# Mamba mixer: re-paced woven gate matmuls on the tensor engine, with the fifth gate tile pair computed in the tail of the head loop

A Trainium2 kernel in raw Bass, reviewed for correctness before it was run.

## The reference

~~~python
import math
import jax
import jax.numpy as jnp
from jax import lax
import numpy as np
D_MODEL = 1024
BATCH = 1
SEQ = 256
DEPTH = 4
CHUNK = 64
N_MIXERS = 3
N_LAYERS_A = (DEPTH + 2) // 3
N_LAYERS_B = (DEPTH + 1) // 3
N_LAYERS_C = DEPTH // 3
RMS_EPS = 1e-6
N_MOD = 6
D_FF = -(-8 * D_MODEL // (3 * 256)) * 256
M_D_INNER = 2 * D_MODEL
M_HEAD_DIM = 64
M_HEADS = M_D_INNER // M_HEAD_DIM
M_GROUPS = 8
M_D_STATE = 128
M_D_CONV = 4
M_CONV_DIM = M_D_INNER + 2 * M_GROUPS * M_D_STATE
M_D_IN_PROJ = M_D_INNER + M_CONV_DIM + M_HEADS
R_HEAD_DIM = 64
R_HEADS = D_MODEL // R_HEAD_DIM
R_DECAY_LORA = max(32, int(round(1.8 * D_MODEL ** 0.5 / 32)) * 32)
R_AAA_LORA = max(32, int(round(1.8 * D_MODEL ** 0.5 / 32)) * 32)
R_GATE_LORA = max(32, int(round(0.6 * D_MODEL ** 0.8 / 32)) * 32)
R_GN_EPS = 64e-5
F_HEAD_DIM = 64
F_HEADS = D_MODEL // F_HEAD_DIM
Q_BLOCK = 128
kernel_name = 'hybrid_ssd_rwkv7_fox_adaln_trunk'
def rms_norm(x, w, eps=RMS_EPS):
    xf = x.astype(jnp.float32)
    y = xf * lax.rsqrt(jnp.mean(xf * xf, axis=-1, keepdims=True) + eps)
    return (y * w.astype(jnp.float32)).astype(x.dtype)
def causal_depthwise_conv(u, w, b):
    k = w.shape[0]
    out = lax.conv_general_dilated(
        u, w[:, None, :], window_strides=(1,), padding=[(k - 1, 0)],
        dimension_numbers=('NWC', 'WIO', 'NWC'), feature_group_count=u.shape[-1])
    return out + b
def segsum(a):
    t = a.shape[-1]
    a_rep = jnp.broadcast_to(a[..., None], a.shape + (t,))
    a_rep = jnp.where(jnp.tril(jnp.ones((t, t), bool), -1), a_rep, 0.0)
    ss = jnp.cumsum(a_rep, axis=-2)
    return jnp.where(jnp.tril(jnp.ones((t, t), bool)), ss, -jnp.inf)
def ssd_chunked(x, dt, A, Bm, Cm):
    b, s, h, p = x.shape
    g, n = Bm.shape[-2:]
    j = h // g
    nc = s // CHUNK
    xd = (x.astype(jnp.float32) * dt[..., None]).reshape(b, nc, CHUNK, g, j, p)
    a = (dt * A).reshape(b, nc, CHUNK, g, j).transpose(0, 3, 4, 1, 2)
    Bc = Bm.astype(jnp.float32).reshape(b, nc, CHUNK, g, n)
    Cc = Cm.astype(jnp.float32).reshape(b, nc, CHUNK, g, n)
    a_cs = jnp.cumsum(a, axis=-1)
    Lmat = jnp.exp(segsum(a))
    scores = jnp.einsum('bclgn,bcmgn->bgclm', Cc, Bc)
    y_diag = jnp.einsum('bgclm,bgjclm,bcmgjp->bclgjp', scores, Lmat, xd)
    decay_states = jnp.exp(a_cs[..., -1:] - a_cs)
    states = jnp.einsum('bclgn,bgjcl,bclgjp->bcgjpn', Bc, decay_states, xd)
    chunk_decay = jnp.exp(a_cs[..., -1])
    def step(carry, inp):
        st, dec = inp
        return carry * dec[..., None, None] + st, carry
    init = jnp.zeros((b, g, j, p, n), jnp.float32)
    _, prev = lax.scan(step, init, (jnp.moveaxis(states, 1, 0), jnp.moveaxis(chunk_decay, -1, 0)))
    prev = jnp.moveaxis(prev, 0, 1)
    y_off = jnp.einsum('bclgn,bcgjpn,bgjcl->bclgjp', Cc, prev, jnp.exp(a_cs))
    return (y_diag + y_off).reshape(b, s, h, p).astype(x.dtype)
def mamba2_mixer(h, in_w, conv_w, conv_b, dt_bias, A_log, d_skip, norm_w, out_w):
    b, s, _ = h.shape
    zxbcdt = h @ in_w
    z, xbc, dt = jnp.split(zxbcdt, [M_D_INNER, M_D_INNER + M_CONV_DIM], axis=-1)
    xbc = jax.nn.silu(causal_depthwise_conv(xbc, conv_w, conv_b))
    xs, Bm, Cm = jnp.split(xbc, [M_D_INNER, M_D_INNER + M_GROUPS * M_D_STATE], axis=-1)
    xs = xs.reshape(b, s, M_HEADS, M_HEAD_DIM)
    Bm = Bm.reshape(b, s, M_GROUPS, M_D_STATE)
    Cm = Cm.reshape(b, s, M_GROUPS, M_D_STATE)
    dt = jax.nn.softplus((dt + dt_bias).astype(jnp.float32))
    A = -jnp.exp(A_log.astype(jnp.float32))
    y = ssd_chunked(xs, dt, A, Bm, Cm) + xs * d_skip[:, None]
    yg = (y.reshape(b, s, M_D_INNER) * jax.nn.silu(z)).reshape(b, s, M_GROUPS, -1)
    yg = rms_norm(yg, norm_w.reshape(M_GROUPS, -1)).reshape(b, s, M_D_INNER)
    return yg @ out_w
def rwkv7_mixer(h, mix, w_rkv, w0, w1, w2, a0, a1, a2, g1, g2, k_k, k_a, r_k, lnx_w, lnx_b, out_w):
    b, s, d = h.shape
    f32 = jnp.float32
    dx = jnp.pad(h, ((0, 0), (1, 0), (0, 0)))[:, :-1] - h
    xs = h[None] + dx[None] * mix[:, None, None, :]
    r, k, v = jnp.einsum('nbsd,nde->nbse', xs[:3], w_rkv)
    w_log = -jax.nn.softplus(-(w0 + jnp.tanh(xs[3] @ w1) @ w2)) - 0.5
    decay = jnp.exp(-jnp.exp(w_log.astype(f32)))
    a = jax.nn.sigmoid(a0 + (xs[4] @ a1) @ a2)
    g = jax.nn.sigmoid(xs[5] @ g1) @ g2
    def heads(t):
        return t.reshape(b, s, R_HEADS, R_HEAD_DIM).astype(f32)
    kk = heads(k * k_k)
    kk = kk / jnp.maximum(jnp.linalg.norm(kk, axis=-1, keepdims=True), 1e-12)
    k = k * (1 + (a - 1) * k_a)
    rh, kh, vh, ah, wh = heads(r), heads(k), heads(v), heads(a), heads(decay)
    def step(state, inp):
        r_t, w_t, k_t, v_t, kk_t, bb_t = inp
        sa = jnp.einsum('bhij,bhj->bhi', state, -kk_t)
        state = (state * w_t[:, :, None, :] + sa[..., None] * bb_t[:, :, None, :]
                 + v_t[..., None] * k_t[:, :, None, :])
        return state, jnp.einsum('bhij,bhj->bhi', state, r_t)
    tm = lambda t: jnp.moveaxis(t, 1, 0)
    s0 = jnp.zeros((b, R_HEADS, R_HEAD_DIM, R_HEAD_DIM), f32)
    _, y = lax.scan(step, s0, (tm(rh), tm(wh), tm(kh), tm(vh), tm(kk), tm(kk * ah)))
    y = jnp.moveaxis(y, 0, 1)
    mu = jnp.mean(y, axis=-1, keepdims=True)
    var = jnp.mean(jnp.square(y - mu), axis=-1, keepdims=True)
    y = ((y - mu) * lax.rsqrt(var + R_GN_EPS)).reshape(b, s, d) * lnx_w + lnx_b
    bonus = jnp.sum(rh * kh * r_k, axis=-1, keepdims=True) * vh
    y = (y + bonus.reshape(b, s, d)).astype(h.dtype)
    return (y * g) @ out_w
def fox_mixer(h, qkvf_w, fgate_b, q_norm_w, k_norm_w, out_w):
    b, s, d = h.shape
    proj = h @ qkvf_w
    q, k, v, f = jnp.split(proj, [d, 2 * d, 3 * d], axis=-1)
    q = rms_norm(q.reshape(b, s, F_HEADS, F_HEAD_DIM), q_norm_w).transpose(0, 2, 1, 3)
    k = rms_norm(k.reshape(b, s, F_HEADS, F_HEAD_DIM), k_norm_w).transpose(0, 2, 1, 3)
    v = v.reshape(b, s, F_HEADS, F_HEAD_DIM).transpose(0, 2, 1, 3)
    log_f = jax.nn.log_sigmoid((f + fgate_b).astype(jnp.float32))
    cum = jnp.cumsum(log_f, axis=1).transpose(0, 2, 1)
    scale = F_HEAD_DIM ** -0.5
    outs = []
    for qb in range(s // Q_BLOCK):
        q0 = qb * Q_BLOCK
        kend = q0 + Q_BLOCK
        logits = jnp.einsum('bhqd,bhkd->bhqk', q[:, :, q0:kend], k[:, :, :kend]).astype(jnp.float32) * scale
        logits = logits + cum[:, :, q0:kend, None] - cum[:, :, None, :kend]
        mask = (q0 + jnp.arange(Q_BLOCK))[:, None] >= jnp.arange(kend)[None, :]
        p = jax.nn.softmax(jnp.where(mask, logits, -jnp.inf), axis=-1)
        outs.append(jnp.einsum('bhqk,bhkd->bhqd', p.astype(v.dtype), v[:, :, :kend]))
    o = jnp.concatenate(outs, axis=2).transpose(0, 2, 1, 3).reshape(b, s, d)
    return o @ out_w
def swiglu_ffn(h, w1, w3, w2):
    return (jax.nn.silu(h @ w1) * (h @ w3)) @ w2
def setup_inputs(seed: int = 0) -> dict:
    key = jax.random.key(seed)
    keys = jax.random.split(key, 48)
    counter = [0]
    f32 = jnp.float32
    def nk():
        counter[0] += 1
        return keys[counter[0] - 1]
    def nrm(shape, scale):
        return jax.random.normal(nk(), shape, f32) * scale
    def unif(shape, lo, hi):
        return jax.random.uniform(nk(), shape, f32, lo, hi)
    D = D_MODEL
    na, nb, nc = N_LAYERS_A, N_LAYERS_B, N_LAYERS_C
    inv = lambda n: n ** -0.5
    x = nrm((BATCH, SEQ, D), 1.0)
    c = nrm((BATCH, D), 1.0)
    ada_w = nrm((DEPTH, D, N_MOD * D), 0.1 * inv(D))
    ada_b = nrm((DEPTH, N_MOD * D), 0.02)
    norm1_w = 1.0 + nrm((DEPTH, D), 0.02)
    norm2_w = 1.0 + nrm((DEPTH, D), 0.02)
    ffn_w1 = nrm((DEPTH, D, D_FF), inv(D))
    ffn_w3 = nrm((DEPTH, D, D_FF), inv(D))
    ffn_w2 = nrm((DEPTH, D_FF, D), inv(D_FF))
    m_in_w = nrm((na, D, M_D_IN_PROJ), inv(D))
    m_conv_w = nrm((na, M_D_CONV, M_CONV_DIM), inv(M_D_CONV))
    m_conv_b = nrm((na, M_CONV_DIM), 0.02)
    dt0 = jnp.exp(unif((na, M_HEADS), math.log(1e-3), math.log(1e-1)))
    m_dt_bias = dt0 + jnp.log(-jnp.expm1(-dt0))
    m_A_log = jnp.log(unif((na, M_HEADS), 1.0, 16.0))
    m_D = 1.0 + nrm((na, M_HEADS), 0.1)
    m_norm_w = 1.0 + nrm((na, M_D_INNER), 0.02)
    m_out_w = nrm((na, M_D_INNER, D), inv(M_D_INNER))
    r_mix = unif((nb, 6, D), 0.0, 1.0)
    r_w_rkv = nrm((nb, 3, D, D), inv(D))
    r_w0 = unif((nb, D), -6.0, 1.0)
    r_w1 = nrm((nb, D, R_DECAY_LORA), inv(D))
    r_w2 = nrm((nb, R_DECAY_LORA, D), 0.5 * inv(R_DECAY_LORA))
    r_a0 = nrm((nb, D), 0.1)
    r_a1 = nrm((nb, D, R_AAA_LORA), inv(D))
    r_a2 = nrm((nb, R_AAA_LORA, D), 0.5 * inv(R_AAA_LORA))
    r_g1 = nrm((nb, D, R_GATE_LORA), inv(D))
    r_g2 = nrm((nb, R_GATE_LORA, D), inv(R_GATE_LORA))
    r_k_k = 0.85 + nrm((nb, D), 0.02)
    r_k_a = 1.0 + nrm((nb, D), 0.02)
    r_r_k = nrm((nb, R_HEADS, R_HEAD_DIM), 0.1)
    r_lnx_w = 1.0 + nrm((nb, D), 0.02)
    r_lnx_b = nrm((nb, D), 0.02)
    r_out_w = nrm((nb, D, D), inv(D))
    f_qkvf_w = nrm((nc, D, 3 * D + F_HEADS), inv(D))
    f_fgate_b = unif((nc, F_HEADS), 1.0, 5.0)
    f_q_norm_w = 1.0 + nrm((nc, F_HEAD_DIM), 0.02)
    f_k_norm_w = 1.0 + nrm((nc, F_HEAD_DIM), 0.02)
    f_out_w = nrm((nc, D, D), inv(D))
    return {
        'x': x, 'c': c, 'ada_w': ada_w, 'ada_b': ada_b,
        'norm1_w': norm1_w, 'norm2_w': norm2_w,
        'ffn_w1': ffn_w1, 'ffn_w3': ffn_w3, 'ffn_w2': ffn_w2,
        'm_in_w': m_in_w, 'm_conv_w': m_conv_w, 'm_conv_b': m_conv_b,
        'm_dt_bias': m_dt_bias, 'm_A_log': m_A_log, 'm_D': m_D,
        'm_norm_w': m_norm_w, 'm_out_w': m_out_w,
        'r_mix': r_mix, 'r_w_rkv': r_w_rkv, 'r_w0': r_w0, 'r_w1': r_w1, 'r_w2': r_w2,
        'r_a0': r_a0, 'r_a1': r_a1, 'r_a2': r_a2, 'r_g1': r_g1, 'r_g2': r_g2,
        'r_k_k': r_k_k, 'r_k_a': r_k_a, 'r_r_k': r_r_k,
        'r_lnx_w': r_lnx_w, 'r_lnx_b': r_lnx_b, 'r_out_w': r_out_w,
        'f_qkvf_w': f_qkvf_w, 'f_fgate_b': f_fgate_b,
        'f_q_norm_w': f_q_norm_w, 'f_k_norm_w': f_k_norm_w, 'f_out_w': f_out_w,
    }
def reference(x, c, ada_w, ada_b, norm1_w, norm2_w, ffn_w1, ffn_w3, ffn_w2,
              m_in_w, m_conv_w, m_conv_b, m_dt_bias, m_A_log, m_D, m_norm_w, m_out_w,
              r_mix, r_w_rkv, r_w0, r_w1, r_w2, r_a0, r_a1, r_a2, r_g1, r_g2,
              r_k_k, r_k_a, r_r_k, r_lnx_w, r_lnx_b, r_out_w,
              f_qkvf_w, f_fgate_b, f_q_norm_w, f_k_norm_w, f_out_w):
    cond = jax.nn.silu(c)
    ia = ib = ic = 0
    for i in range(DEPTH):
        mod = (cond @ ada_w[i] + ada_b[i])[:, None, :]
        sh1, sc1, gt1, sh2, sc2, gt2 = jnp.split(mod, N_MOD, axis=-1)
        h = rms_norm(x, norm1_w[i]) * (1 + sc1) + sh1
        kind = i % N_MIXERS
        if kind == 0:
            y = mamba2_mixer(h, m_in_w[ia], m_conv_w[ia], m_conv_b[ia], m_dt_bias[ia],
                             m_A_log[ia], m_D[ia], m_norm_w[ia], m_out_w[ia])
            ia += 1
        elif kind == 1:
            y = rwkv7_mixer(h, r_mix[ib], r_w_rkv[ib], r_w0[ib], r_w1[ib], r_w2[ib],
                            r_a0[ib], r_a1[ib], r_a2[ib], r_g1[ib], r_g2[ib],
                            r_k_k[ib], r_k_a[ib], r_r_k[ib], r_lnx_w[ib], r_lnx_b[ib], r_out_w[ib])
            ib += 1
        else:
            y = fox_mixer(h, f_qkvf_w[ic], f_fgate_b[ic], f_q_norm_w[ic], f_k_norm_w[ic], f_out_w[ic])
            ic += 1
        x = x + (1 + gt1) * y
        h = rms_norm(x, norm2_w[i]) * (1 + sc2) + sh2
        x = x + (1 + gt2) * swiglu_ffn(h, ffn_w1[i], ffn_w3[i], ffn_w2[i])
    return x
_drawn_inputs = setup_inputs
def setup_inputs(seed=0):
    import zlib
    import numpy as np
    out = dict(_drawn_inputs(seed))
    spreads = {}
    factors = {'r_w1': 4.009,
     'r_w2': 4.121,
     'r_a0': 2.889,
     'r_k_k': 8.0,
     'r_k_a': 4.964,
     'r_lnx_w': 6.085,
     'r_lnx_b': 5.798,
     'f_q_norm_w': 8.0,
     'f_k_norm_w': 8.0}
    for name, (base, spread) in spreads.items():
        noise = np.random.default_rng([zlib.crc32(name.encode()), seed]).standard_normal(out[name].shape)
        drawn = base * np.exp(spread * noise) if base else spread * noise
        out[name] = jnp.asarray(drawn.astype(out[name].dtype))
    for name, factor in factors.items():
        out[name] = (out[name] * factor).astype(out[name].dtype)
    return out
~~~

## The kernel before

This version passed the check below.

Parts that the change does not touch are left out, as marked.

~~~python
from contextlib import ExitStack
import math
import numpy as np
import concourse.bass as bass
from concourse import mybir
ALU = mybir.AluOpType
ACT = mybir.ActivationFunctionType
AX = mybir.AxisListType
F32 = mybir.dt.float32
F32R = mybir.dt.float32r
P = 128
D = 1024
S = 256
DEPTH = 4
KD = D // P
TT = S // P
NB = 512
DFF = 2816
KF = DFF // P
M_IN = 2048
M_KT = M_IN // P
M_XBC = 4096
M_G = 8
M_H = 32
HD = 64
R_H = 16
LORA = 64
LORA_G = 160
CH = 64
NC = S // CH
EPS = 1e-6
R_GN_EPS = 64e-5
E_HALF = math.exp(-0.5)
UNIT = 1024
SLOT = 2 * UNIT
RING = 4
UNITS = 5
NADA = 24
EARLY = 4
WOVEN = 4
REFILL = (5, 9, 13, 17, 21, 26)
BEFORE_SUMS = max(EARLY + 1, WOVEN + 2)
MIXER_REDUCED = {8: 2, 10: 3, 13: 4}
NEG = -1e30
VECTORS = [("c", KD), ("norm1_w", 4 * KD), ("norm2_w", 4 * KD), ("m_conv_w", 256), ("m_conv_b", 64),
           ("m_norm_w", 32), ("r_mix", 48), ("r_w0", 8), ("r_a0", 8), ("r_k_k", 8), ("r_k_a", 8),
           ("r_r_k", 8), ("r_lnx_w", 8), ("r_lnx_b", 8), ("ada_b", 192)]
COL = {}
# ... lines 49 to 52 left out
NVEC = _at
NVT = -(-NVEC // P)
N_ROWS = 1
VEC_LAYOUT = {"c": "a d -> (a d)", "ada_b": "a d -> (a d)", "norm1_w": "a d -> (a d)", "norm2_w": "a d -> (a d)", "m_conv_w": "a b d -> (a b d)",
# ... lines 57 to 69 left out
def trunk(nc, t, out):
    with ExitStack() as ctx:
        def sb(name, shape):
            return ctx.enter_context(nc.sbuf_tensor(name, shape, F32))
        def sem(name):
            return ctx.enter_context(nc.semaphore(name))
        base = -(-nc.sbuf_base // 32) * 32
        ARENA = 25600
# ... lines 78 to 94 left out
        neg = sb("neg", [P, 384])
        sel = sb("sel", [P, M_H])
        ident_r = ctx.enter_context(nc.sbuf_tensor("ident_r", [P, P], F32R))
        neg_r = ctx.enter_context(nc.sbuf_tensor("neg_r", [P, P], F32R))
        sel_r = ctx.enter_context(nc.sbuf_tensor("sel_r", [P, M_H], F32R))
# ... lines 100 to 102 left out
        eye_c = sb("eye_c", [P, CH])
        wnar = sb("wnar", [P, KD, M_H])
        small = sb("small", [P, 8])
        epsc = sb("epsc", [P, 3])
        dskip = sb("dskip", [P, 2, M_KT])
        qkw = sb("qkw", [P, 2])
        nbias = sb("nbias", [P, M_H])
        rowb = sb("rowb", [P, 208])
        pend = sb("pend", [P, KD, NC])
        w_base = nc.sbuf_base
        assert w_base % 32 == 0
        w_hi = ctx.enter_context(nc.sbuf_tensor("w_hi", [P, UNITS, UNIT], F32R))
        w_lo = ctx.enter_context(nc.sbuf_tensor("w_lo", [P, UNITS, UNIT], F32R))
        assert nc.sbuf_base == w_base + 4 * 2 * UNITS * UNIT
        wn_hi = ctx.enter_context(nc.sbuf_tensor("wn_hi", [P, KD, M_H], F32R))
        wn_lo = ctx.enter_context(nc.sbuf_tensor("wn_lo", [P, KD, M_H], F32R))
# ... lines 119 to 128 left out
        psum_acc = [ctx.enter_context(nc.psum_tensor(f"psum_acc{i}", [P, NB], F32)) for i in range(4)]
        psum_act = [ctx.enter_context(nc.psum_tensor(f"psum_act{i}", [P, NB], F32)) for i in range(2)]
        psum_dve = [ctx.enter_context(nc.psum_tensor(f"psum_dve{i}", [P, NB], F32)) for i in range(2)]
        def carve(off, *dims):
# ... lines 133 to 135 left out
            if len(dims) == 2:
                v = v.rearrange("p (a b) -> p a b", a=dims[0])
            elif len(dims) == 3:
                v = v.rearrange("p (a b c) -> p a b c", a=dims[0], b=dims[1])
            elif len(dims) == 4:
                v = v.rearrange("p (a b c d) -> p a b c d", a=dims[0], b=dims[1], c=dims[2])
            return v
# ... lines 143 to 155 left out
        m_rows = part("m_rows", 18112, 384)
        m_narrow = carve(8192, S)[0:M_H, :]
        f_narrow = carve(10240, S)[0:M_H, :]
        zs = carve(15360, 2, NB)
        rsm = carve(16512, 2, S)
        dtv = carve(18560, 5, TT, M_H)
        fqk = carve(0, 2, KD, S)
        fv = carve(4096, TT, D)
# ... lines 164 to 175 left out
        NE = 2 * R_H
# ... lines 177 to 262 left out
        def load_ffn(l):
            pending = [(pl, 4 * m + k) for pl, m in ffn_parts(l) for k in range(4)]
            for i in range(KF // 2):
                for m, w in enumerate(("ffn_w1", "ffn_w3")):
                    load_cols(split, ("up", l, i, m), t[w][l], i * 256)
                    if pending and i and not (m and i % 4 == 3):
                        load_ada(*pending.pop(0))
            for i in range(KF // 2):
# ... lines 271 to 275 left out
        for l in range(DEPTH):
            if l % 3 == 0:
# ... lines 278 to 284 left out
                for i in range(8):
                    load_down(split, ("mout", o), t["m_out_w"][o], i)
                    if l == 0 and 3 <= i < 7:
                        load_ada(0, 13 + i)
            elif l % 3 == 1:
                for i in range(2):
                    load_cols(add, ("rkv", 1, i), t["r_w_rkv"][0, 1], i * 256)
# ... lines 292 to 335 left out
        def _(pe):
# ... lines 337 to 367 left out
            def close_aux(last):
                jobs["aux"] += 1
                last.then_inc(aux_full, 1)
                return jobs["aux"]
            def note(name):
                mark[name] = (jobs["act"], jobs["dve"])
            def read_out(who, n):
# ... lines 375 to 391 left out
            def freed(key, who):
                release[key_of[key]] = ({"act": act_full, "dve": dve_full}[who], jobs[who])
            def mm3(o, l, r, start=True, stop=True):
                mm(o, l[0], r[0], start, False)
                mm(o, l[0], r[1], False, False)
                return mm(o, l[1], r[0], False, stop)
            count = {"which": 0, "unit": 0, "unit_used": 0, "down": 0}
            def next_unit():
                u = count["unit"]
                count["unit"] += 1
                pe.wait_ge(split_ready, u + 1)
                return w_hi[:, u % UNITS, :], w_lo[:, u % UNITS, :]
            def unit_read(last):
                count["unit_used"] += 1
                last.then_inc(unit_used, 1)
                unit_release.append((unit_used, count["unit_used"]))
            def bank_read(who):
                unit_release.append(({"act": act_full, "dve": dve_full}[who], jobs[who]))
            def down(key, nk, rhs, between, ready=None):
# ... lines 411 to 416 left out
                for k in range(nk - 2):
                    if ready:
                        ready(k)
                    w = next_unit()
                    for f in range(KD):
                        o, fs = place(f)
                        start = k == 0 and f % 2 == 0
                        last = mm3(o, (w[0][:, fs], w[1][:, fs]), rhs(k), start, False)
                    unit_read(last)
                ends = nk - 2, nk - 1
                for k in ends:
                    if ready:
                        ready(k)
                w = [next_unit() for k in ends]
                unit_release.extend([(acc_full, 4 * d + 4)] * 2)
                for f in range(KD):
                    o, fs = place(f)
                    for k, stop in zip(range(2), (False, True)):
                        last = mm3(o, (w[k][0][:, fs], w[k][1][:, fs]), rhs(ends[k]), False, stop)
                    if f % 2:
                        last.then_inc(acc_full, 1)
                for j in range(4):
                    between(j)
            def h_parts(k, r=slice(0, S)):
                need = KD * (count.get("split norms", 0) - 1) + k + 1
                if need > count.get("h waited", 0):
# ... lines 443 to 445 left out
            def two_tiles(who):
                b = open_bank(who)
                for u in range(2):
                    w = [v.rearrange("p (k c) -> p k c", k=KD) for v in next_unit()]
                    for k in range(KD):
                        last = mm3(b[:, u * S:(u + 1) * S], (w[0][:, k, :], w[1][:, k, :]), h_parts(k), k == 0, k == KD - 1)
                    if u == 0:
                        unit_read(last)
                close_bank(who, last)
                bank_read(who)
            def h_high(k):
                need = KD * (count["split norms"] - 1) + k + 1
                pe.wait_ge(h_hi_ready, need)
                return h_hi2[count["which"]][:, k, :]
            def first_tiles(who, narrow=False, more=None):
                bn = None
                if narrow and who == "act":
                    if jobs["act"]:
                        pe.wait_ge(act_free, jobs["act"])
                    bn, b = psum_act[jobs["act"] % 2], psum_act[(jobs["act"] + 1) % 2]
                else:
                    if narrow:
                        bn = open_bank("act")
                    b, b2 = open_bank(who), open_bank(more) if more else None
                w = [[v.rearrange("p (k c) -> p k c", k=KD) for v in next_unit()] for u in range(2)]
                for k in range(KD):
                    h = h_high(k)
                    if narrow:
                        mm(bn[0:M_H, 0:S], wn_hi[:, k, :], h, k == 0, False)
                        mm(bn[0:M_H, 0:S], wn_lo[:, k, :], h, False, False)
                    for u in range(2):
                        o = b[:, u * S:(u + 1) * S]
                        mm(o, w[u][0][:, k, :], h, k == 0 and u == 0, False)
                        mm(o, w[u][1][:, k, :], h, False, False)
                if more:
                    w.append([v.rearrange("p (k c) -> p k c", k=KD) for v in next_unit()])
                    for k in range(KD):
                        mm(b2[:, 0:S], w[2][0][:, k, :], h_high(k), k == 0, False)
                        mm(b2[:, 0:S], w[2][1][:, k, :], h_high(k), False, False)
                for k in range(KD):
                    low = h_parts(k)[1]
                    if narrow:
                        last = mm(bn[0:M_H, 0:S], wn_hi[:, k, :], low, False, k == KD - 1)
                        if k == KD - 1:
                            close_bank("act", last)
                    for u in range(2):
                        last = mm(b[:, u * S:(u + 1) * S], w[u][0][:, k, :], low, False, k == KD - 1)
                        if k == KD - 1 and u == 0:
                            unit_read(last)
                close_bank(who, last)
                bank_read(who)
                if more:
                    for k in range(KD):
                        last = mm(b2[:, 0:S], w[2][0][:, k, :], h_parts(k)[1], False, k == KD - 1)
                    unit_read(last)
                    w = [v.rearrange("p (k c) -> p k c", k=KD) for v in next_unit()]
                    for k in range(KD):
                        last = mm3(b2[:, S:2 * S], (w[0][:, k, :], w[1][:, k, :]), h_parts(k), k == 0, k == KD - 1)
                    close_bank(more, last)
                    bank_read(more)
            def two_tiles_raw(key, who, src):
                n = arrive(pe, key)
# ... lines 508 to 557 left out
            def norm(l, which):
                bank = []
                def pair(j):
                    if not bank:
                        bank.append(open_bank("act"))
                    added = count["down"] and j < 2
                    if added:
                        pe.wait_ge(pair_added, 2 * (count["down"] - 1) + j + 1)
                    for k in (2 * j,) if added else (2 * j, 2 * j + 1):
                        if not added:
                            pe.wait_ge(nsq_ready, 5 * norms[0] + (j + 1 if j < 3 else k - 2))
                        last = mm(bank[0][:, 0:S], ones[:, :], nsq[:, k, :], k == 0, k == KD - 1)
                    if j < 3:
                        return
                    close_bank("act", last)
                    if l and which == 0:
                        reduce_part(l, 2)
                    if count["down"]:
# ... lines 576 to 591 left out
            def ffn(l):
                note(("ffn", l))
                for i in range(KF // 2):
                    if i == 0:
                        first_tiles("act", more="dve")
                    else:
                        two_tiles("act")
                        two_tiles("dve")
                reduced = dict(ffn_reduced(l))
                def ready(k):
                    reduced_at(k, reduced)
                    pe.wait_ge(g_split, KF // 2 * l + k // 2 + 1)
                down(("down2", l), KF, lambda k: (g_hi[:, k, :], g_lo[:, k, :]), norm(l + 1, 0) if l + 1 < DEPTH else x_out, ready)
            def mamba(o):
                pe.wait_ge(wn_split, 1 if o == 0 else 3)
                note(("conv", o))
                for i in range(16):
                    two_tiles("dve") if i else first_tiles("dve", narrow=True)
                    if i == 1:
                        narrow(m_narrow, jobs["act"], M_H)
                note(("xT", o))
                if count["down"]:
                    pe.wait_ge(acc_free, 4 * count["down"])
                place = {"step": 0}
                def weave(steps):
                    for at in range(place["step"], place["step"] + steps):
                        g, u, k = at // (2 * KD), at // KD % 2, at % KD
                        if k == 0:
                            place["w"] = [v.rearrange("p (k c) -> p k c", k=KD) for v in next_unit()]
                        w_h, w_l = place["w"]
                        last = mm3(psum_acc[g][:, u * S:(u + 1) * S], (w_h[:, k, :], w_l[:, k, :]), h_parts(k), k == 0, k == KD - 1)
                        if k == KD - 1 and u == 0:
                            unit_read(last)
                        elif k == KD - 1:
                            last.then_inc(woven_full, 1)
                            unit_release.append((woven_full, WOVEN * o + g + 1))
                    place["step"] += steps
                weave(12)
                pe.wait_ge(xbc_silu, 16 * o + 8)
                def score(g):
                    b = open_bank("act")
                    mm(b[:, 0:256], xbcT[:, 16 + g, 0:P], xbcT[:, 24 + g, :])
                    close_bank("act", mm(b[:, 256:384], xbcT[:, 16 + g, P:S], xbcT[:, 24 + g, P:S]))
                for j in range(8):
                    b = open_bank("dve")
                    for tt in range(TT):
                        for u in range(2):
                            last = tr(b[:, (2 * tt + u) * P:(2 * tt + u + 1) * P], xbcT[:, 2 * j + u, tt * P:(tt + 1) * P])
                    close_bank("dve", last)
                    if j == 1:
                        running_sums(dtv[:, 4], M_H, 1 if o == 0 else 3)
                        pe.wait_ge(xbc_silu, 16 * o + 16)
                    if j >= 2:
                        score(j - 2)
                    if j == 5:
                        rows_at = sum_rows(m_pieces, 1 + o * 2)
                    weave(2)
                for g in (6, 7):
                    score(g)
                    weave(2)
                note(("head", o))
                for h in range(M_H + 4):
                    if h < M_H:
                        if h == 0:
                            pe.wait_ge(selectors_ready, 3)
                            read_out("dve", rows_at)
                        b = open_bank("act")
                        this = sel_r[0:96, h:h + 1].broadcast_to([96, P])
                        mm(b[:, 0:384], this, m_rows[0:96, :], True, False)
                        close_bank("act", mm(on_diagonals(b), neg_r[:, :], repeated(ident_r), False, True))
                        weave(1)
                    if h >= 4 and h % 2 == 0:
                        p = (h - 4) // 2
                        pe.wait_ge(gmat_ready, M_H // 2 * o + p + 1)
                        b = open_bank("dve")
                        for tt in range(TT):
                            for q in range(2):
                                hh, oo = 2 * p + q, slice(HD * q, HD * q + HD)
                                last = mm(b[oo, tt * P:256], xd[:, tt, hh * HD:(hh + 1) * HD], dec[:, decay_place(hh), 256 * tt:256 + 128 * tt], tt == 0, tt == 1)
                        close_bank("dve", last)
                note(("z", o))
                def square_sums(g):
                    pe.wait_ge(sq_ready, M_G * o + g + 1)
                    b = open_bank("act")
                    mm(b[:, 0:256], ones[:, :], sqz[:, 2 * g, :], True, False)
                    close_bank("act", mm(b[:, 0:256], ones[:, :], sqz[:, 2 * g + 1, :], False, True))
                def normed(k):
                    if 1 <= k <= M_G - EARLY:
                        square_sums(EARLY + k - 1)
                    if o == 0:
                        reduced_at(k, {at: (0, m) for at, m in MIXER_REDUCED.items()})
                    pe.wait_ge(yn_ready, M_G * o + k // 2 + 1)
                for i in range(WOVEN, BEFORE_SUMS):
                    two_tiles("act")
                    note(("zdone", o, i))
                for g in range(EARLY):
                    square_sums(g)
                for i in range(BEFORE_SUMS, M_G):
                    two_tiles("act")
                    note(("zdone", o, i))
                pe.wait_ge(woven_read, WOVEN * (o + 1))
                down(("mout", o), M_KT, lambda k: (y_hi[:, k, :], y_lo[:, k, :]), norm(3 * o, 1), normed)
            def fox():
                pe.wait_ge(wn_split, 2)
                note("fox")
                def head_sums(j):
                    pe.wait_ge(f_sq, j + 1)
                    b = open_bank("dve")
                    close_bank("dve", mm(b[:, :], halves[:, :], fsq[:, j % 2, :]))
                for i in range(8):
                    if i == 0:
                        copied = jobs["act"] + 1
                        first_tiles("act", narrow=True)
                    else:
                        two_tiles("act")
                    if i == 1:
                        narrow(f_narrow, copied, R_H)
                    if i == 6:
                        running_sums(ffv[:, 3], R_H, 2)
                    if i:
                        head_sums(i - 1)
                head_sums(7)
                value_job = {}
                def value_steps(n0, n1):
                    if n0 == 0:
                        value_job["bank"] = open_bank("dve")
                        value_job["first"] = count["unit"] % UNITS
                        for u in range(2):
                            next_unit()
                    b, first = value_job["bank"], value_job["first"]
                    def unit_pair(w, k):
                        at = w[:, first, k * P:(k + 1) * P]
                        return bass.AP(w, at.offset, [[UNITS * UNIT, P], [((first + 1) % UNITS - first) * UNIT, 2], [1, P]])
                    for n in range(n0, n1):
                        tt, k = n // KD, n % KD
                        last = mm3(b[:, tt * 256:(tt + 1) * 256], h_parts(k, slice(tt * P, (tt + 1) * P)),
                                   (unit_pair(w_hi, k), unit_pair(w_lo, k)), k == 0, k == KD - 1)
                    if n1 == TT * KD:
                        close_bank("dve", last)
                        bank_read("dve")
                        bank_read("dve")
                for i in range(3):
                    value_steps(0, TT * KD)
                    if i == 0:
# ... lines 736 to 739 left out
                        rows_at = close_bank("act", last)
                note("foxhead")
                pe.wait_ge(f_qk, 8)
                pe.wait_ge(acc_free, 4 * count["down"])
# ... lines 744 to 789 left out
            def rwkv():
                note("rwkv")
                note("kproj")
                b, last = open_two("dve"), [None, None]
                w = [slot(arrive(pe, ("rkv", 1, i))).rearrange("p (k c) -> p k c", k=KD) for i in range(2)]
                for k in range(KD):
                    pe.wait_ge(xk_ready, k + 1)
                    for i in range(2):
                        for u in range(2):
                            last[i] = mm(b[i][:, u * S:(u + 1) * S], w[i][:, k, u * P:(u + 1) * P], r_xsB[:, k, :], k == 0 and u == 0, k == KD - 1)
                close_two("dve", *last)
                release[key_of["rkv", 1, 0]] = (dve_full, jobs["dve"] - 1)
# ... lines 802 to 844 left out
                pe.wait_ge(xs_ready, 4)
                note("rproj")
                two_tiles_raw(("rkv", 0, 0), "act", r_xsR)
                note("ksum")
                for j in range(4):
                    pe.wait_ge(r_a2p, j + 1)
# ... lines 851 to 880 left out
                def each(who, pair, lh, rh):
                    b, last = open_two(who), [None, None]
                    for turn in range(2):
                        for e in range(8):
                            for s in range(2):
                                pr = half(turn ^ s)
                                E = 8 * (2 * pair + s) + e
# ... lines 888 to 907 left out
                def product(lv, pair):
# ... lines 909 to 914 left out
                    for i in range(8):
                        for odd in range(2):
                            E = 16 * pair + 2 * i + odd
# ... lines 918 to 920 left out
                    for s in range(2):
                        b = open_bank("act")
                        for m in range(4):
                            E = 8 * (2 * pair + s) + 2 * m
# ... lines 925 to 945 left out
                def between_pairs(lv):
# ... lines 947 to 949 left out
                    if lv == 1:
                        values(1)
                    elif lv == 2:
                        values(3)
                    elif lv == 3:
                        turned(r_v)
                    elif lv == 5:
                        gate_pair(1)
                        turned(r_s)
                def behind_growth(lv):
                    if lv == 1:
                        values(2)
                    elif lv == 2:
                        turned(r_xsA)
                    elif lv == 3:
                        for j in range(4):
                            bonus(j)
                    elif lv == 4:
                        gate_pair(0)
                    else:
# ... lines 970 to 981 left out
                for lv in range(1, 6):
# ... lines 983 to 987 left out
                    behind_growth(lv)
                note("chunks")
                for pair in range(2):
                    pe.wait_ge(aux_free, grown[pair])
                    for hf, who in enumerate(("act", "dve")):
                        b, last = open_two(who), [None, None]
                        for turn in range(2):
                            for e in range(4):
                                for s in range(2):
                                    pr = half(turn ^ s)
                                    E = 8 * (2 * pair + s) + 4 * hf + e
# ... lines 999 to 1021 left out
                G, H = by_entry(r_GH[:, :, 0, :]), by_entry(r_GH[:, :, 1, :])
# ... lines 1023 to 1057 left out
                close_aux(outer((open_aux(),), (3,))[0])
                note("gn")
                read_out("dve", jobs["dve"])
                pe.wait_ge(aux_free, jobs["aux"])
# ... lines 1062 to 1106 left out
            for l in range(DEPTH):
                if l % 3 == 0:
                    mamba(l // 3)
                elif l % 3 == 1:
                    rwkv()
                else:
# ... lines 1113 to 1115 left out
        def _(dve):
            V = nc.vector
# ... lines 1118 to 1145 left out
            def adaln(l, i, first=0, count=4):
# ... lines 1147 to 1149 left out
                for quarter in range(first, first + count):
                    k, hf = divmod(quarter, 2)
                    if (k, hf) == (0, 1) and counts.get("ada_slot_used"):
                        dve.wait_ge(ada_used, counts["ada_slot_used"])
                    o = v[:, hf * NB:(hf + 1) * NB]
                    raw, scale = slot(n)[:, k * D + hf * NB:k * D + (hf + 1) * NB], col("c", 2 * k4 + k)
                    if k4 == 0 and k == 0:
                        ins = V.tensor_scalar(o, raw, scale, None, ALU.mult)
                    else:
                        ins = V.scalar_tensor_tensor(out=o, in0=raw, scalar=scale, in1=o, op0=ALU.mult, op1=ALU.add)
                    if quarter == 3:
                        tell(ins, ada_used, hold=False)
                    elif count < 4:
                        tell(ins)
                    else:
# ... lines 1165 to 1170 left out
            def stream(until):
                if not rwkv_done[0]:
                    until = min(until, before_rwkv)
                while at["load"] < len(loads):
                    n = at["load"]
                    if n in unit_of:
# ... lines 1177 to 1188 left out
                        release[n] = (split_ready, unit_of[n] + 2)
                    elif keys[n][0] == "ada":
                        if u_next(n) >= until:
                            return
# ... lines 1193 to 1205 left out
            def next_part():
                while at["load"] not in unit_of and keys[at["load"]][0] != "ada":
                    at["load"] += 1
                assert keys[at["load"]][0] == "ada", keys[at["load"]]
                adaln(*keys[at["load"]][1:])
                at["load"] += 1
            def u_next(n):
                while n < len(loads) and n not in unit_of:
                    n += 1
                return unit_of[n] if n in unit_of else n_units[0]
# ... lines 1216 to 1269 left out
            def residual(g, units):
                for j in range(4):
                    dve.wait_ge(acc_full, 4 * res[0] + j + 1)
                    for u in range(2):
                        k = 2 * j + u
                        tell(V.scalar_tensor_tensor(out=x[:, k, :], in0=psum_acc[j][:, u * S:(u + 1) * S], scalar=gate[:, g, k:k + 1],
                                                    in1=x[:, k, :], op0=ALU.mult, op1=ALU.add),
                             acc_free if u else seventh_ready if j == 3 else dve_step, hold=False)
                    if j in (1, 2) and res[0] + 1 < 2 * DEPTH:
                        k = 2 * j - 2
                        dve.wait_ge(nsq_ready, 5 * norms[0] + j)
# ... lines 1281 to 1283 left out
            def ffn(l):
# ... lines 1285 to 1298 left out
                if l in (1, 2):
                    split_narrow(l + 1, R_H if l == 1 else M_H)
                for k, part in ffn_reduced(l):
                    stream(first_unit("down2", l, 0) + k + 1 + UNITS)
# ... lines 1303 to 1305 left out
            def mamba(o):
# ... lines 1307 to 1312 left out
                for j in range(16):
# ... lines 1314 to 1316 left out
                    for tap in range(1, 4):
                        sft = 3 - (3 - tap)
                        for u in range(2):
                            c = 2 * j + u
                            w = col("m_conv_w", o * 128 + (3 - tap) * 32 + c)
                            ins = V.scalar_tensor_tensor(out=xbcT[:, c, sft:S], in0=b[:, u * S:(u + 1) * S - sft], scalar=w,
                                                         in1=xbcT[:, c, sft:S], op0=ALU.mult, op1=ALU.add)
                            give(ins) if (tap == 3 and u == 1) else tell(ins)
                if o == 0:
                    dve.wait_ge(qkw_landed, 16 * 4)
# ... lines 1327 to 1331 left out
                tell(V.scalar_tensor_tensor(out=dtv[:, 4], in0=dtv[:, 3], scalar=-1.0,
                                            in1=rowb[:, 64 + o * 32:96 + o * 32].unsqueeze(1).broadcast_to([P, TT, M_H]),
                                            op0=ALU.mult, op1=ALU.mult), a_ready)
                for j in range(8):
# ... lines 1336 to 1341 left out
                    if j == 1:
                        sum_pieces(dtv[:, 0], dtv[:, 2], m_pieces, M_H, (-1.0, 1.0), dtv[:, 1])
                    if j == 5:
                        sum_rows(m_rows)
                    if j == 4:
                        stream(f0 + 36)
                    if j >= 4 and o == 0:
                        quarters(1)
                    if j == 7:
                        stream(f0 + 37)
                a0 = mark[("head", o)][0]
                def pair_out(p):
                    b = take()
                    give(V.scalar_tensor_tensor(out=xbcT[:, p, :], in0=xbcT[:, p, :], scalar=dskip[:, o, p:p + 1],
                                                in1=b[:, 0:256], op0=ALU.mult, op1=ALU.add))
                for h in range(0, M_H, 2):
                    if h >= 4:
                        pair_out((h - 4) // 2)
                    dve.wait_ge(act_free, a0 + h + 2)
                    v = dec[:, decay_place(h):decay_place(h) + 2, :]
                    tell(V.tensor_tensor(v, v, scT[:, h // 4, :].unsqueeze(1).broadcast_to([P, 2, 384]), ALU.mult), gmat_ready)
                    if o == 0 and h % 8 != 4:
                        quarters(2 if h % 8 == 6 else 1)
                    for r in REFILL:
                        if r in (h, h + 1):
                            stream(f0 + 32 + UNITS + 1 + REFILL.index(r))
                    if o == 0 and h % 8 == 4:
                        quarters(1)
                pair_out(14)
                pair_out(15)
                def gated(g):
                    stream(f0 + 32 + 2 * g + UNITS)
                    if g < WOVEN:
                        dve.wait_ge(woven_read, WOVEN * o + g + 1)
                    else:
                        dve.wait_ge(act_free, mark[("zdone", o, g)][0])
                    tell(V.tensor_tensor(flat(xbcT[:, 2 * g:2 * g + 2, :]), flat(xbcT[:, 2 * g:2 * g + 2, :]), zs[:, g % 2, :], ALU.mult), yz_ready)
                def normed(g):
# ... lines 1380 to 1387 left out
                m0 = first_unit("mout", o, 0)
                for g in range(BEFORE_SUMS):
                    gated(g)
                for g in range(BEFORE_SUMS - EARLY):
                    normed(g)
                for g in range(BEFORE_SUMS, M_G):
                    normed(g - EARLY)
                    gated(g)
# ... lines 1396 to 1459 left out
            def rwkv():
# ... lines 1461 to 1531 left out
                def both(pair, near, near_mask, far):
                    for i in range(2):
                        for q in range(2):
                            b = take_aux()[:, :].rearrange("p (e a d) -> p e a d", e=4, a=2)
                            E = slice(8 * (2 * pair + q) + 4 * i, 8 * (2 * pair + q) + 4 * i + 4)
# ... lines 1537 to 1551 left out
                def between_pairs(lv):
                    if lv == 2:
                        tell(V.tensor_tensor(flat(r_a), flat(r_raw), flat(r_k), ALU.mult))
                        tell(V.tensor_tensor(flat(r_k), flat(r_k), flat(r_E), ALU.mult))
                        tell(V.tensor_tensor(r_a[:, :, :], r_a[:, :, :], wide("r_r_k", 0), ALU.mult), r_v2p)
                    elif lv in (3, 4):
                        both(lv - 3, r_before, before_c[:, :], r_upto)
                def gated_bonus(j):
# ... lines 1560 to 1648 left out
            for i in range(8):
                next_part()
                if i == 3:
                    split_narrow(1, M_H)
                if i == 6:
                    dve.wait_ge(vcol_ready, 1)
# ... lines 1655 to 1658 left out
            for l in range(DEPTH):
# ... lines 1660 to 1662 left out
                if l % 3 == 0:
                    mamba(l // 3)
                elif l % 3 == 1:
                    rwkv()
                else:
# ... lines 1668 to 1676 left out
        def _(act):
            A = nc.scalar.activation
# ... lines 1679 to 1772 left out
            def mamba(o):
# ... lines 1774 to 1776 left out
                if o == 0:
                    act.wait_ge(nbias_landed, 32)
                give(A(m_narrow, b[0:M_H, 0:S], ACT.Identity, bias=nbias[0:M_H, o:o + 1]))
                def time_steps():
                    log1p_exp(dtv, M_H)
                    if o == 0:
                        act.wait_ge(row_landed, 16 * N_ROWS)
# ... lines 1784 to 1812 left out
                for g in range(M_G):
                    b = take()
                    give(A(scT[:, g, :], b[:, 0:384], ACT.Copy))
                for h in range(M_H):
                    b = take()
                    if h == 0:
                        act.wait_ge(pieces_ready, 1 + o * 2)
                    if h >= 6 and h % 2 == 0:
                        act.wait_ge(dve_full, mark[("head", o)][1] + (h - 6) // 2 + 1)
                    tell(A(dec[:, decay_place(h), 0:256], b[:, 0:256], ACT.Exp, bias=dtv[:, 1, 0, h:h + 1]))
# ... lines 1823 to 1825 left out
                def gated(g):
                    stream(f0 + 32 + 2 * g + UNITS)
                    if g == 0:
                        act.wait_ge(dve_full, mark[("head", o)][1] + M_H // 2 - 1)
                    if g >= 2:
                        act.wait_ge(yz_ready, M_G * o + g - 1)
                    if g < WOVEN:
                        act.wait_ge(woven_full, WOVEN * o + g + 1)
                        tell(A(zs[:, g % 2, :], psum_acc[g][:, :], ACT.Silu), woven_read)
                    else:
# ... lines 1836 to 1846 left out
                m0 = first_unit("mout", o, 0)
                for g in range(BEFORE_SUMS):
                    gated(g)
                    if g:
                        squares(g - 1)
                log_exp_table()
                for g in range(EARLY):
                    inv_rms(g)
                squares(BEFORE_SUMS - 1)
                for g in range(BEFORE_SUMS, M_G):
                    gated(g)
                    squares(g)
# ... lines 1859 to 1920 left out
            def rwkv():
# ... lines 1922 to 1975 left out
                def key_tokens():
                    for j in range(4):
                        b = take()
                        for q in range(2):
                            E = 16 * (j // 2) + 8 * q + 4 * (j % 2)
# ... lines 1981 to 1990 left out
                for lv in range(1, 6):
                    inverse_turned(0)
                    if lv == 1:
                        features(r_v, 1)
                    elif lv == 2:
                        features(r_v, 3)
                    elif lv == 3:
# ... lines 1998 to 2104 left out
        def _(pool):
            G = nc.gpsimd
# ... lines 2107 to 2180 left out
_OUTS = [((1, S, D), 'float32')]
def kernel(**inputs):
# ... lines 2183 to 2188 left out
    for name in inputs:
        a = _np.ascontiguousarray(inputs[name])
        arrays[f"in_{name}_dram"] = a
        args[name] = nc.dram_tensor(f"in_{name}_dram", a.shape, _mybir.dt.from_np(a.dtype), kind="ExternalInput").ap()
    outs = []
    for i, (shape, dtype) in enumerate(_OUTS):
        dt = _mybir.dt.from_np(_np.dtype(dtype))
        outs.append(nc.dram_tensor(f"out_{i}_dram", shape, dt, kind="ExternalOutput").ap())
# ... lines 2197 to 2200 left out
~~~

## The change

The tensor-engine program of the Mamba mixer spreads the matmuls of the first four gate tile pairs between transposes, scores and heads. The change moves four of these steps forward, to where the engine waits for the convolution's SiLU and the running sums, so that the woven work ends at head 27 instead of head 31. The fifth gate tile pair is then started in the last head iterations, which have no decay matmul of their own, and finished straight after the loop. The aim is to fill idle tensor-engine time there without changing the arithmetic or the order of bank jobs.

~~~diff
--- before.py
+++ after.py
@@ -638,19 +638,36 @@
                         for u in range(2):
                             last = tr(b[:, (2 * tt + u) * P:(2 * tt + u + 1) * P], xbcT[:, 2 * j + u, tt * P:(tt + 1) * P])
                     close_bank("dve", last)
                     if j == 1:
+                        weave(2)
                         running_sums(dtv[:, 4], M_H, 1 if o == 0 else 3)
                         pe.wait_ge(xbc_silu, 16 * o + 16)
                     if j >= 2:
                         score(j - 2)
                     if j == 5:
                         rows_at = sum_rows(m_pieces, 1 + o * 2)
-                    weave(2)
+                    weave(2 if j else 4)
                 for g in (6, 7):
                     score(g)
                     weave(2)
                 note(("head", o))
+                first_gate = {"step": 0}
+                def gate_steps(steps):
+                    for at in range(first_gate["step"], first_gate["step"] + steps):
+                        u, k = at // KD, at % KD
+                        if at == 0:
+                            first_gate["bank"] = open_bank("act")
+                        if k == 0:
+                            first_gate["w"] = [v.rearrange("p (k c) -> p k c", k=KD) for v in next_unit()]
+                        w_h, w_l = first_gate["w"]
+                        last = mm3(first_gate["bank"][:, u * S:(u + 1) * S], (w_h[:, k, :], w_l[:, k, :]), h_parts(k), k == 0, k == KD - 1)
+                        if k == KD - 1 and u == 0:
+                            unit_read(last)
+                        elif k == KD - 1:
+                            close_bank("act", last)
+                            bank_read("act")
+                    first_gate["step"] += steps
                 for h in range(M_H + 4):
                     if h < M_H:
                         if h == 0:
                             pe.wait_ge(selectors_ready, 3)
@@ -658,11 +675,14 @@
                         b = open_bank("act")
                         this = sel_r[0:96, h:h + 1].broadcast_to([96, P])
                         mm(b[:, 0:384], this, m_rows[0:96, :], True, False)
                         close_bank("act", mm(on_diagonals(b), neg_r[:, :], repeated(ident_r), False, True))
-                        weave(1)
+                        if h < M_H - 4:
+                            weave(1)
                     if h >= 4 and h % 2 == 0:
                         p = (h - 4) // 2
+                        if h >= M_H:
+                            gate_steps(4 if h == M_H else 3)
                         pe.wait_ge(gmat_ready, M_H // 2 * o + p + 1)
                         b = open_bank("dve")
                         for tt in range(TT):
                             for q in range(2):
@@ -680,9 +700,11 @@
                         square_sums(EARLY + k - 1)
                     if o == 0:
                         reduced_at(k, {at: (0, m) for at, m in MIXER_REDUCED.items()})
                     pe.wait_ge(yn_ready, M_G * o + k // 2 + 1)
-                for i in range(WOVEN, BEFORE_SUMS):
+                gate_steps(2 * KD - first_gate["step"])
+                note(("zdone", o, WOVEN))
+                for i in range(WOVEN + 1, BEFORE_SUMS):
                     two_tiles("act")
                     note(("zdone", o, i))
                 for g in range(EARLY):
                     square_sums(g)
~~~

## The check

The check is the build for the chip, then a run in the instruction-level simulator with its race detector on. The run must end, and the outputs must be finite and agree with the reference within bounds. The ways it can end:

A. it passes
B. a data race: two accesses to the same memory (SBUF, PSUM or DRAM) that nothing orders, a PSUM bank conflict among them
C. a semaphore race: a wait that different increments can meet, or an increment or clear that is not ordered with a wait and can change what the wait sees
D. deadlock or hang: instructions wait on each other for ever, whether the build finds the cycle, the simulator stops, or the run times out
E. NaN or inf turns up in an output or on the way
F. wrong values: finite, but they differ from the reference by more than the check allows
G. a read of memory that was never written or still holds another tile's data, or an access out of bounds
H. the build refuses the kernel: no space, an operand or instruction that the hardware rules do not allow, or a check of the builder such as low-precision accumulation
I. the chip stops the program with an error

## The review, before the run

**Step totals.** There are WOVEN · 2 · KD = 64 woven steps.
- Before: 12 + 8·2 + 2·2 + 32 = 64.
- After: 12, then 4 at j=0, 2+2 at j=1, 12 for j=2..7, 4 for g=6,7, and 28 heads. That is 64 again.
- The new gate takes 4 at h=32, 3 at h=34, then `2 * KD - first_gate["step"]` = 9. That is 16, as in `two_tiles`.

**Act banks.** `gate_steps` opens its act bank at h=32, when the `h < M_H` branch no longer opens any. The gate is still the act job after head 31, so ACT's job order, bank parity and `("zdone", o, WOVEN)` are unchanged. The second `start=True` in that bank comes after the first half is complete, as in `two_tiles`. Safe.

**Unit releases.** `unit_read` for the first unit and `bank_read("act")` after `close_bank` append in unit order. Safe.

**Arithmetic.** Operands, shapes and dtypes are those of `two_tiles`. No numerical risk.

**Units against the refill schedule.** This is the place to distrust. `next_unit` blocks on `pe.wait_ge(split_ready, u + 1)`. The splits are issued at fixed points of the DVE program, and the diff leaves those points and `REFILL` alone. The convolution uses units f0..f0+31, so woven step s needs unit f0+32+s//8.

- Unit f0+34 moves from j=2 to j=1. By the ring formula it should have been split during the convolution; those lines are hidden.
- Unit f0+35 moves from j=6 to j=4. DVE runs `stream(f0 + 36)` in its j=4 trip. That trip needs PE's bank j=4, which is closed before the weave. Fine.
- Unit f0+36 moves from h=0 to g=6. `stream(f0 + 37)` at DVE j=7 needs bank 7, already closed. Fine.
- Unit f0+37 is needed at step 40. Head h formerly ran step 32+h, so it was wanted at h=8. Head h now runs step 36+h, so it is wanted at **h=4**.

DVE splits f0+37 through `stream(f0 + 32 + UNITS + 1 + REFILL.index(r))` with r=5, which gives until = f0+38. The limit reads as exclusive, from `if u_next(n) >= until: return`. Since r=5 lies in (4, 5), the call sits at the end of DVE's h=4 trip. Two waits stand before it:

1. `pair_out(0)` takes the DVE bank of pair 0. PE fills that bank in trip h=4, after `weave(1)`.
2. `dve.wait_ge(act_free, a0 + h + 2)` wants a0+6, so ACT must have finished head 5. PE has closed only heads 0..4 when it stops in the h=4 weave.

So PE waits for `split_ready` of f0+37. DVE waits for PE's pair 0 bank and, through ACT, for head 5. Both follow PE's wait in program order. If ACT also refills at `REFILL` heads (its lines are hidden), it would likewise need head 5. The ring slot is no obstacle, since unit f0+32 was released in `weave(12)`; only the place of the `stream` call is wrong. The old code had slack: PE reached h=8 before needing this unit, while the refill needed PE only up to head 5.

The later refills have no such cycle. Unit f0+38 is wanted at h=12 and refilled in DVE trip h=8, which needs only head 9. Unit f0+39 is wanted at h=20 and refilled in trip h=12. Units f0+40 and f0+41 are refilled in trips h=16 and h=20, before the new gate uses them.

The remaining doubt is hidden code: the body of `stream`, the definition of `f0`, and any other earlier `stream` call. A hidden earlier call reaching f0+38 would make the visible `stream(f0 + 37)` at j=7 pointless, so it is unlikely.

Least trusted place: `weave(1)` at h=4 against REFILL[0] = 5, in the first Mamba layer.

Chances: A 7%, B 1%, C 1%, D 88%, E 0.5%, F 1%, G 1%, H 0.5%, I 0%.

Forecast: D

## The result

The version deadlocked.

~~~text
DeadlockException: Deadlock detected!
simulate(): machine quiescent with 14 timeline(s) still parked — deadlock:
  core 0 I-1257: parked on DeviceAcquire { device: Engine { engine: PE, component: WAIT_STAGE }, role: OTHER, parts: DeviceParts { mask: 65535, mode: 0 } }
  core 0 I-1257: parked on SemWait { wait: SyncWait { sync_type: semaphore, id: 120, ant_name: Some("unit_split_ready"), wait_mode: sem_ge_imm, wait_value: Some(38), wait_reg: None }, receive_overhead_ns: 29 }
  core 0 I-1258: parked on DeviceAcquire { device: Engine { engine: PE, component: WAIT_STAGE }, role: OTHER, parts: DeviceParts { mask: 65535, mode: 0 } }
  core 0 I-1259: parked on DeviceAcquire { device: Engine { engine: PE, component: WAIT_STAGE }, role: OTHER, parts: DeviceParts { mask: 65535, mode: 0 } }
  core 0 I-1261: parked on DeviceAcquire { device: Engine { engine: PE, component: WAIT_STAGE }, role: OTHER, parts: DeviceParts { mask: 65535, mode: 0 } }
  core 0 I-15210: parked on SemWait { wait: SyncWait { sync_type: semaphore, id: 102, ant_name: Some("dve_bank_full"), wait_mode: sem_ge_imm, wait_value: Some(29), wait_reg: None }, receive_overhead_ns: 7 }
  core 0 I-15212: parked on DeviceAcquire { device: Engine { engine: DVE, component: WAIT_STAGE }, role: OTHER, parts: DeviceParts { mask: 65535, mode: 0 } }
  core 0 I-19336: parked on SemWait { wait: SyncWait { sync_type: semaphore, id: 100, ant_name: Some("act_bank_full"), wait_mode: sem_ge_imm, wait_value: Some(28), wait_reg: None }, receive_overhead_ns: 8 }
  core 0 I-19338: parked on DeviceAcquire { device: Engine { engine: Activation, component: WAIT_STAGE }, role: OTHER, parts: DeviceParts { mask: 65535, mode: 0 } }
  core 0 I-19340: parked on DeviceAcquire { device: Engine { engine: Activation, component: WAIT_STAGE }, role: OTHER, parts: DeviceParts { mask: 65535, mode: 0 } }
  core 0 I-22733: parked on SemWait { wait: SyncWait { sync_type: semaphore, id: 109, ant_name: Some("acc_free"), wait_mode: sem_ge_imm, wait_value: Some(4), wait_reg: None }, receive_overhead_ns: 8 }
  core 0 I-22802: parked on SemWait { wait: SyncWait { sync_type: semaphore, id: 120, ant_name: Some("unit_split_ready"), wait_mode: sem_ge_imm, wait_value: Some(38), wait_reg: None }, receive_overhead_ns: 0 }
  Core 0: PE waits for DVE, DVE waits for PE.
  Core 0: PE is stuck at I-1257 (Matmult, kernel.py:382): unit_split_ready (Sem120) is 37 and must be >= 38. DVE I-15216 (TensorTensor, kernel.py:1209) would add 1, but comes 4 instructions after I-15210, where DVE is stuck; 394 more instructions would add to it.
[cut]
~~~

## The repair

A later version passed the same check. Against the failing version:

~~~diff
--- before.py
+++ after.py
@@ -32,19 +32,19 @@
 R_GN_EPS = 64e-5
 E_HALF = math.exp(-0.5)
 UNIT = 1024
 SLOT = 2 * UNIT
 RING = 4
 UNITS = 5
 NADA = 24
 EARLY = 4
 WOVEN = 4
-REFILL = (5, 9, 13, 17, 21, 26)
+REFILL = (1, 5, 9, 13, 17, 22)
 BEFORE_SUMS = max(EARLY + 1, WOVEN + 2)
 MIXER_REDUCED = {8: 2, 10: 3, 13: 4}
 NEG = -1e30
 VECTORS = [("c", KD), ("norm1_w", 4 * KD), ("norm2_w", 4 * KD), ("m_conv_w", 256), ("m_conv_b", 64),
            ("m_norm_w", 32), ("r_mix", 48), ("r_w0", 8), ("r_a0", 8), ("r_k_k", 8), ("r_k_a", 8),
            ("r_r_k", 8), ("r_lnx_w", 8), ("r_lnx_b", 8), ("ada_b", 192)]
 COL = {}
 _at = 0
 for _n, _r in VECTORS:
~~~

## Why

**Where each engine stands.** In program order, PE's head trip h=4 closes head 4's act bank, runs `weave(1)`, waits for `gmat_ready`, and only then fills and closes the dve bank of pair 0. DVE's trip h=4 begins with `pair_out((h - 4) // 2)`, which takes that bank. It next runs `dve.wait_ge(act_free, a0 + h + 2)`, and only later reaches the `stream` call for r=5.

**Which step PE needs.** A woven unit covers KD = 8 steps, and the convolution uses 32 units. Unit f0+37 is therefore first read at step 40. Before the change, 12 + 16 + 4 = 32 steps came ahead of the heads, so step 40 fell at h=8. The change adds four steps to the transpose loop, two through `weave(2 if j else 4)` at j=0 and two through the extra `weave(2)` at j=1. Now 36 steps precede the heads, and step 40 falls at h=4.

**Which step DVE offers.** `REFILL` still began with 5, which lies in `(h, h+1)` for h=4. The call `stream(f0 + 32 + UNITS + 1 + REFILL.index(r))` then has the limit f0+38, so it splits unit f0+37. The preceding call, `stream(f0 + 37)` at j=7, stops after unit f0+36.

**The cycle.** PE waits in `weave(1)` at h=4 for the split of unit f0+37. DVE holds that split behind its take of pair 0's bank, which PE closes only after `weave(1)`. Had DVE passed that, its next wait needs head 5, which PE also closes later.

**The message.** `unit_split_ready (Sem120) is 37 and must be >= 38` is the value after 37 units, 0 to 36. `next_unit` waits for u + 1, so PE wants unit 37, which is f0+37 with f0 = 0 in the first layer. DVE is parked on `dve_bank_full`, and the adding instruction "comes 4 instructions after I-15210", as the trip's order predicts. ACT, parked on `act_bank_full` at 28, fits an engine that has drained head 4 and waits for head 5. In the version before, PE went through heads 5 to 7 before wanting the unit, so DVE's trip h=4 could finish.

**The repair.** Only `REFILL` changes. Its first entry, 1, puts the split of f0+37 in DVE's trip h=0. That trip has no `pair_out`, and its `act_free` wait needs heads 0 and 1 only. PE closes both before h=4, and their woven steps use unit f0+36, already split. The ring slot was last used by unit f0+32, which was released in `weave(12)`. The cycle is removed, not hidden: the waits stay and the producer moves ahead of them.

The other entries also shift one place earlier, and 26 becomes 22. The arithmetic does not need them for this cycle: with 9 kept for f0+38, PE wants that unit at h=12 and DVE's trip h=8 needs PE only up to head 9. By the same arithmetic any first entry from 0 to 3 would break the cycle, while 4 would not, since it selects trip h=4 again (not run). Nothing in `gate_steps` or in the note of `("zdone", o, WOVEN)` takes part.

**Not settled.** The absolute values 29 and 28 cannot be counted out, because some bank jobs lie in lines left out. The waits on `acc_free` and the second wait on `unit_split_ready` belong to instructions not printed. They look like engines held up behind the cycle. Whether moving only the first entry would pass was not run.

## On a chip

It would hang on a chip too: PE's matmul and DVE's bank wait each need an increment that lies later in the other engine's program. This rests on the code's own order and on the Trainium skill's page "Debugging Trainium Hangs", which names an unsatisfiable set of semaphore waits as a cause of hangs.

## The review in hindsight

The review named the cause and the right letter. The deciding step was to turn "Head h now runs step 36+h, so it is wanted at **h=4**" into a comparison with the DVE trip that splits the unit, and then to list the waits ahead of that call. It found both of them, and the tool shows DVE parked on a `dve_bank_full` wait, the kind of the first. It also read the limit of `stream` as exclusive from `if u_next(n) >= until: return`; the semaphore value of 37 agrees with `stream(f0 + 37)` having been the last refill.

Checking units f0+38 to f0+41 against their own refill trips left the first entry as the only cyclic one it found; it did not work through the last entry, 26, which supplies f0+42. The repair moves that entry from 5 to 1, along with the others. The review's total of 64 steps could not have shown the fault, since the total was unchanged. No real flaw stands in the way of the conclusion.

## What to carry to other kernels

When consuming work is moved earlier on one engine, recompute for each ring unit the trip in which it is now first wanted, and compare it with the trip in which the other engine produces it. Before calling the producer early enough, list every wait ahead of it in its own program and check, through any third engine too, that none of them needs something the consumer does only after the point where it blocks. Here the totals balanced and the ring slot was free, and four steps of shift still closed a cycle because the refill table kept its old trips.
